# A change to a kernel

A Trainium2 kernel in raw Bass. Each change is traced through the code before it is run; then its result is given, and at the end why.

## The inputs

From the reference program:

~~~python
D_MODEL = 1024
BATCH = 1
SEQ = 256
DEPTH = 2
N_MIXERS = 2
DIFF_HEAD_DIM = 64
DIFF_HEADS = D_MODEL // (2 * DIFF_HEAD_DIM)
MOBA_HEAD_DIM = 64
MOBA_HEADS = D_MODEL // MOBA_HEAD_DIM
MOBA_BLOCK = 256
MOBA_TOPK = 3
Q_BLOCK = 128
MOBA_Q_CHUNK = 16
D_FF = 2816
N_EXPERTS = 8
TOP_K_EXPERTS = 2
D_EXPERT = 3584
NORM_EPS = 1e-6
SUBLN_EPS = 1e-5
N_DIFF_LAYERS = (DEPTH + 1) // 2
N_MOBA_LAYERS = DEPTH // 2
kernel_name = 'hybrid_diffattn_moba_moe_trunk'
_drawn_inputs = setup_inputs
def setup_inputs(seed: int = 0) -> dict:
    key = jax.random.key(seed)
    ks = jax.random.split(key, 18)
    D = D_MODEL
    nrm = jax.random.normal
    return {
        'x': nrm(ks[0], (BATCH, SEQ, D), jnp.float32),
        'norm_mix': 1.0 + 0.02 * nrm(ks[1], (DEPTH, D), jnp.float32),
        'norm_ffn': 1.0 + 0.02 * nrm(ks[2], (DEPTH, D), jnp.float32),
        'diff_w_qkv': nrm(ks[3], (N_DIFF_LAYERS, D, 3 * D), jnp.float32) * D ** -0.5,
        'diff_w_o': nrm(ks[4], (N_DIFF_LAYERS, D, D), jnp.float32) * D ** -0.5,
        'diff_lambda': 0.1 * nrm(ks[5], (N_DIFF_LAYERS, 4, DIFF_HEAD_DIM), jnp.float32),
        'diff_subln': 1.0 + 0.02 * nrm(ks[6], (N_DIFF_LAYERS, 2 * DIFF_HEAD_DIM), jnp.float32),
        'moba_w_qkv': nrm(ks[7], (N_MOBA_LAYERS, D, 3 * D), jnp.float32) * D ** -0.5,
        'moba_w_o': nrm(ks[8], (N_MOBA_LAYERS, D, D), jnp.float32) * D ** -0.5,
        'ffn_w_gate': nrm(ks[9], (N_DIFF_LAYERS, D, D_FF), jnp.float32) * D ** -0.5,
        'ffn_w_up': nrm(ks[10], (N_DIFF_LAYERS, D, D_FF), jnp.float32) * D ** -0.5,
        'ffn_w_down': nrm(ks[11], (N_DIFF_LAYERS, D_FF, D), jnp.float32) * D_FF ** -0.5,
        'moe_router': nrm(ks[12], (N_MOBA_LAYERS, D, N_EXPERTS), jnp.float32) * D ** -0.5,
        'moe_w_gate': nrm(ks[13], (N_MOBA_LAYERS, N_EXPERTS, D, D_EXPERT), jnp.float32) * D ** -0.5,
        'moe_w_up': nrm(ks[14], (N_MOBA_LAYERS, N_EXPERTS, D, D_EXPERT), jnp.float32) * D ** -0.5,
        'moe_w_down': nrm(ks[15], (N_MOBA_LAYERS, N_EXPERTS, D_EXPERT, D), jnp.float32) * D_EXPERT ** -0.5,
        'final_norm': 1.0 + 0.02 * nrm(ks[16], (D,), jnp.float32),
    }
def setup_inputs(seed=0):
    import zlib
    import numpy as np
    out = dict(_drawn_inputs(seed))
    spreads = {}
    factors = {}
    for name, (base, spread) in spreads.items():
        noise = np.random.default_rng([zlib.crc32(name.encode()), seed]).standard_normal(out[name].shape)
        drawn = base * np.exp(spread * noise) if base else spread * noise
        out[name] = __import__('jax').numpy.asarray(drawn.astype(out[name].dtype))
    for name, factor in factors.items():
        out[name] = (out[name] * factor).astype(out[name].dtype)
    return out
~~~

## The kernel

This version passes the check below. Parts that the changes do not touch are left out, as marked.

~~~python
import math
from contextlib import ExitStack
import numpy as np
import concourse.bass as bass
from concourse import mybir
F32 = mybir.dt.float32
F32R = mybir.dt.float32r
I32 = mybir.dt.int32
U32 = mybir.dt.uint32
ALU = mybir.AluOpType
ACT = mybir.ActivationFunctionType
AX = mybir.AxisListType
P = 128
GROUP = 512
RING = 7
HL = 12
AHEAD = 8
# ... lines 18 to 21 left out
def trunk(nc, x, norm_mix, norm_ffn, diff_w_qkv, diff_w_o, diff_lambda, diff_subln, moba_w_qkv, moba_w_o,
          ffn_w_gate, ffn_w_up, ffn_w_down, moe_router, moe_w_gate, moe_w_up, moe_w_down, final_norm, out):
    _, T, D = x.shape
    TB = T // P
    KD = D // P
    FF = ffn_w_gate.shape[2]
    E, DE = moe_w_gate.shape[1], moe_w_gate.shape[3]
    W = 512
    NF = -(-FF // W)
    NE = DE // W
    FBW = W // P
    PAIRS = D // P
    UNITS = PAIRS * TB
# ... lines 35 to 45 left out
    QKV = [("qk", 0), ("v", 0), ("qk", 1), ("qk", 2), ("v", 1), ("qk", 3)]
# ... lines 47 to 51 left out
        for kind, j in QKV:
# ... lines 53 to 100 left out
    MAX_ITEMS = E + 3
# ... lines 102 to 105 left out
    with ExitStack() as ctx:
        def sb(name, shape, dt=F32, stack=ctx):
            return stack.enter_context(nc.sbuf_tensor(name, shape, dt))
        def sem(name):
# ... lines 110 to 117 stand in the diff
            wlo.append(sb(f"wlo{slot}", [P, SLOT], F32R))
# ... lines 119 to 124 stand in the diff
        resT = sb("resT", [P, KD, T])
        rowbuf = sb("rowbuf", [P, TB, D])
        rt = sb("rt", [P, KD, E])
        ident = sb("ident", [P, P])
        ones = sb("ones", [P, P])
        before = sb("before", [P, P])
        slotno = sb("slotno", [P, P])
        gain_rows = sb("gain_rows", [40, P])
        gain_cols = sb("gain_cols", [P, 40])
        small = sb("small", [P, 16])
        ssq = sb("ssq", [P, 2, TB])
        rstd = sb("rstd", [P, 2, TB])
# ... lines 137 to 165 left out
        hid = hidT[:, 0:2, :].rearrange("p b n -> p (b n)")
        hhi = sb("hhi", [P, FBW, T], F32R)
        hlo = sb("hlo", [P, FBW, T], F32R)
        ihi = sb("ihi", [P, KD, P], F32R)
# ... lines 170 to 182 stand in the diff
        logitT = sb("logitT", [2 * E, T])
        count = pickT[:, :].rearrange("p (a t) -> p a t", a=2)
        chosen = sb("chosen", [P, 2, TB, E])
        member = sb("member", [P, TB, E], F32R)
        pos = sb("pos", [P, 3, E])
        over = sb("over", [P, 5 + E])
        over2 = sb("over2", [P, 2 + E])
        over4 = sb("over4", [P, 4 + E])
# ... lines 191 to 206 stand in the diff
        minus_one = sb("minus_one", [P, TB])
        euler = sb("euler", [P, TB])
# ... lines 209 to 211 left out
        psA = ctx.enter_context(nc.psum_tensor("psA", [P, 2, W], F32))
        psB = ctx.enter_context(nc.psum_tensor("psB", [P, 2, W], F32))
# ... lines 214 to 220 stand in the diff
        lam_in = sem("lam_in")
        gain_in = sem("gain_in")
# ... lines 223 to 229 left out
        scales_set = sem("scales_set")
# ... lines 231 to 236 left out
        sq_done = sem("sq_done")
        sq_added = sem("sq_added")
        norm_mm = sem("norm_mm")
        norm_eps = sem("norm_eps")
        norm_set = sem("norm_set")
# ... lines 242 to 274 left out
        block_added = sem("block_added")
        thi_done = sem("thi_done")
        tlo_done = sem("tlo_done")
        rowT_mm = sem("rowT_mm")
        rows_set = sem("rows_set")
# ... lines 280 to 291 stand in the diff
        gather_mm = sem("gather_mm")
# ... lines 293 to 295 left out
        scratch_set = sem("scratch_set")
        pairs_set = sem("pairs_set")
        pairs_out = sem("pairs_out")
        table_in = sem("table_in")
# ... lines 300 to 305 stand in the diff
        pickT_set = sem("pickT_set")
# ... lines 307 to 310 left out
        m_silu = sem("m_silu")
        m_hid = sem("m_hid")
# ... lines 313 to 319 left out
        block = ctx.enter_context(nc.Block())
# ... lines 321 to 330 stand in the diff
            return t[:, :, :].rearrange("p b n -> p (b n)")[:, 0:w * TB]
# ... lines 332 to 339 left out
        def f(ap):
            return ap.bitcast(F32)
# ... lines 342 to 349 left out
        def part_of(t, s, g, size=1):
            slot = t[s % RING]
# ... lines 352 to 380 left out
        GAIN_ROW = (0, 2 * KD, KD, 3 * KD)
        NORM_OF = {0: 0, 2: 1, 3: 2}
        ADDED = {2: 0, 3: 4}
        PARTS = [(half, tb) for half in range(2) for tb in range(TB)]
        def turned(b, q):
            if b == 0:
                return psY[:, q, :]
            return psA[:, q, :] if q < 2 else psY[:, q - 2, :]
        def raw_block(b, q):
# ... lines 390 to 404 stand in the diff
                sp.dma_start(rowbuf[:, tb, :], x[0, tb * P:(tb + 1) * P, :]).then_inc(x_in[tb], 16)
            for s, (src, groups) in enumerate(slots):
# ... lines 407 to 411 left out
                dst = ring[s % RING][:, 0:groups * GROUP]
                if s in paired:
                    dst = dst.rearrange("p (k a n) -> p k a n", a=2, n=T)
                    first = 0
                    if s == 0:
# ... lines 417 to 420 left out
                        first = 6
                    for a in range(2):
                        sp.dma_start(dst[:, first:, a, :], src[:, first:, a, :]).then_inc(slot_full[s % RING], 16)
                else:
                    dst = dst.rearrange("p (k n) -> p k n", n=src.shape[2])
# ... lines 426 to 432 left out
            def item(i, e):
                for j, (kind, c) in enumerate(item_slots):
                    r = (NS + j) % RING
                    if kind == "down":
                        src = moe_w_down[0][e, c * W:(c + 1) * W, :].rearrange("(g p) n -> p g n", p=P)
                    else:
                        w = moe_w_gate if kind == "gate" else moe_w_up
                        src = w[0][e, :, c * W:(c + 1) * W].rearrange("(k p) n -> p k n", p=P)
# ... lines 441 to 460 left out
        def _(act):
# ... lines 462 to 556 left out
            for layer in range(2):
# ... lines 558 to 568 left out
                for t in range(STEPS):
# ... lines 570 to 589 left out
                    for s in ends[layer][t]:
                        kind, j = QKV[s - s0]
# ... lines 592 to 630 left out
            nc.scalar.copy(rt_parts[:, :, 0:E], rt[:, :, :]).then_inc(rt_split, 1)
            nc.scalar.copy(ident_r[:, :], ident[:, :])
            nc.scalar.copy(count[:, 0, :], ones[:, :])
            nc.scalar.copy(count[:, 1, :], before[:, :]).then_inc(count_set, 1)
            def item_split(i, first, last):
                for m in range(first, last, 2):
                    j, g = m // GS, m % GS
                    if g == 0:
# ... lines 639 to 649 stand in the diff
                act.wait_ge(m_hidT, i * NE + (c + 1))
                nc.scalar.copy(hhi[:, :, place_of(c)], psB[:, 1, :].rearrange("p (b t) -> p b t", t=P)).then_inc(m_hhi, 1)
            def raw_hi(first, n):
# ... lines 653 to 666 stand in the diff
                act.wait_ge(block_added, 2 * q + 2)
# ... lines 668 to 675 left out
                raw_hi(k, 1)
# ... lines 677 to 697 stand in the diff
                act.wait_ge(gate_set, i + 1)
                act.wait_ge(y_stored, 16 * (i + 1))
                act.wait_ge(group_used, used_at(i, 0))
                nc.scalar.activation(out_row(0), psY[:, 0:2, :].rearrange("p b n -> p (b n)"), ACT.Copy,
                                     scale=gate_of_slot[:, 0:1]).then_inc(y_out, 1)
                done = AHEAD + 2
                for c in range(NE):
                    stop = GS * (item_slot["gate", c] + 1) + AHEAD
                    item_split(i, done, stop)
# ... lines 707 to 721 stand in the diff
                act.wait_ge(group_used, used_at(n, 4 * half - 4))
                nc.scalar.activation(yhi[:, half * W:(half + 1) * W], psY[:, half, :], ACT.Copy,
                                     scale=gate_of_slot[:, 0:1]).then_inc(yhi_done, 1)
            act.dma_start(gain, final_norm.partition_broadcast(P)).then_inc(gain_in, 16)
            for part, (half, tb) in enumerate(PARTS):
                act.wait_ge(add_done, part + 1)
# ... lines 728 to 731 left out
            for tb in range(TB):
                act.wait_ge(out_gained, tb + 1)
                part = out_row(tb)[:, 0:W]
                nc.scalar.activation(part, part, ACT.Copy, scale=rstd[:, 1, tb:tb + 1]).then_inc(out_first, 1)
        @block.gpsimd
        def _(pool):
            links = [0]
            def link(ins):
                links[0] += 1
                ins.then_inc(chain_pool, 1)
                pool.wait_ge(chain_pool, links[0])
# ... lines 743 to 767 left out
            nc.gpsimd.tensor_tensor(q_scale[:, 1, :], q_scale[:, 1, :], repeat(second_head[:, 0], 1, PAIRS),
                                    ALU.mult).then_inc(scales_set, 1)
            def root(norm, at):
                pool.wait_ge(norm_eps, norm + 1)
                nc.gpsimd.tensor_tensor(at, at, halfneg[:, 0:TB], ALU.pow).then_inc(norm_set, 1)
# ... lines 773 to 779 left out
                root(norm, rstd_all[:, T:T + TB])
# ... lines 781 to 787 stand in the diff
            nc.gpsimd.iota(pairs[:, :, :, 0], pattern=[[0, 2], [P, TB]], base=0, channel_multiplier=1,
# ... lines 789 to 791 left out
            pool.dma_start(x_rows[T:T + 1, :], f(yhi[0:1, :])).then_inc(scratch_set, 16)
            pool.dma_start(table_of.rearrange("(p b) c -> p (b c)", p=P),
                           table[:, :, :].rearrange("p b c -> p (b c)")).then_inc(scratch_set, 16)
            nc.gpsimd.memset(over[:, 0:5], 0.0)
            nc.gpsimd.memset(over2[:, 0:2], 0.0)
            nc.gpsimd.memset(over4[:, 0:4], 0.0)
# ... lines 798 to 805 stand in the diff
            link(tt(over4[:, 4:4 + E], over2[:, 2:2 + E], over2[:, 0:E], ALU.add))
# ... lines 807 to 815 stand in the diff
            link(tt(hit[:, :, :], hit[:, :, :], repeat(over[:, 5:5 + E], 1, 3), ALU.mult))
            link(tt(hit[:, :, :], hit[:, :, :], repeat(expert_no[:, :], 1, 3), ALU.mult))
            for w in (4, 2):
                link(tt(hit[:, :, 0:w], hit[:, :, 0:w], hit[:, :, w:2 * w], ALU.add))
            link(tt(extra_f[:, 1:4], hit[:, :, 0], hit[:, :, 1], ALU.add))
# ... lines 821 to 848 stand in the diff
                                                 pairs[:, a, tb, :], None).then_inc(pairs_out, 16)
            pool.wait_ge(pairs_out, 16 * 4)
            pool.dma_start(table[:, :, :], table_of.rearrange("(b p) c -> p b c", p=P)).then_inc(table_in, 16)
            pool.wait_ge(table_in, 16)
            n = n_items(pool)
            with pool.Fori(0, n) as i:
                pool.wait_ge(y_out, i + 1)
                nc.gpsimd.tensor_copy(gate_of_slot[:, :], table[:, bass.ds(i + 1, 1), 1]).then_inc(gate_set, 1)
                pool.wait_ge(gather_mm, 2 * i + 2)
                nc.gpsimd.tensor_copy(token_of[:, :], table[:, bass.ds(i + 2, 1), 0]).then_inc(token_set, 1)
                pool.wait_ge(table_in, 16)
# ... lines 860 to 865 stand in the diff
            link(tt(last_token[:, 1:2], last_token[:, 1:2], minus_block[:, :], ALU.add))
            for tb in range(TB):
                nc.gpsimd.tensor_scalar(pickT[:, tb * P:(tb + 1) * P], slotno[:, :], last_token[:, tb:tb + 1], None,
                                        ALU.is_equal).then_inc(pickT_set, 1)
            for a in range(2):
                if a:
                    pool.wait_ge(back_in, 16 * TB)
                for tb in range(TB):
                    nc.gpsimd.indirect_dma_start(rowbuf[:, tb, :], None, out_rows_of[:, :],
                                                 bass.IndirectOffsetOnAxis(row_of[:, a, tb:tb + 1], 0),
                                                 compute_op=ALU.add).then_inc(back_in, 16)
# ... lines 877 to 883 left out
        def _(dve):
            links = [0]
            def link(ins):
                links[0] += 1
                ins.then_inc(chain_dve, 1)
                dve.wait_ge(chain_dve, links[0])
# ... lines 890 to 899 left out
            def normed_lo(b, q):
                dve.wait_ge(xhi_done, 4 * b + q + 1)
                for a in range(2):
                    k, col = 2 * q + a, GAIN_ROW[NORM_OF[b]] + 2 * q + a
# ... lines 904 to 907 left out
            def heads_lo(b, first, last):
                for q in range(first, last):
                    bank = turned(b, q)
# ... lines 911 to 921 left out
            def add_squares(norm, q, part):
                dve.wait_ge(sq_done, 4 * norm + q + 1)
                if q >= 2:
                    dve.wait_ge(sq_added, 4 * norm + q - 1)
                nc.vector.tensor_tensor(sq_first, sq_first, part, ALU.add).then_inc(sq_added, 1)
            def sum_squares(norm):
                for q in range(1, KD // 2):
                    add_squares(norm, q, sq_next if norm else raw_sq[q])
                dve.wait_ge(sq_added, 4 * norm + 3)
                nc.vector.tensor_tensor(sq_next[:, 0:T], sq_first[:, 0:T], sq_first[:, T:2 * T], ALU.add).then_inc(sq_added, 1)
            def norm_column(norm):
                dve.wait_ge(norm_mm, norm + 1)
# ... lines 934 to 940 stand in the diff
                for tb in range(TB):
                    ins = nc.vector.tensor_scalar(hidT[:, 3, tb * P:(tb + 1) * P], ident[:, :],
                                                  rstd_all[:, T + tb:T + tb + 1], None, ALU.mult)
# ... lines 944 to 947 left out
            def copy_qk(layer, idx):
# ... lines 949 to 953 left out
                for a in range(2):
                    pair = 2 * j + a
# ... lines 956 to 991 left out
            def output_rows(layer, u):
                pair, tb = u // TB, u % TB
# ... lines 994 to 1131 left out
            def item_halve(i, first, last, step=4):
                for m in range(first, last, step):
                    j, g = m // GS, m % GS
                    dve.wait_ge(hi_done, used_at(i, m + step))
                    nc.vector.tensor_tensor(item_part(wlo, j, g, step), item_part(ring, j, g, step),
                                            f(hi_of(NG + m, step)), ALU.subtract).then_inc(lo_done, step)
            def raw_lo(first, n):
# ... lines 1139 to 1156 stand in the diff
            dve.wait_ge(block_done, 2)
            add_block(psB[:, 0, :], 2, block_added, 2)
# ... lines 1159 to 1161 left out
            for a in range(2):
                r = resT[:, 6 + a, :]
                nc.vector.tensor_tensor(r, psB[:, 1, a * T:(a + 1) * T], r, ALU.add).then_inc(block_added, 1)
# ... lines 1165 to 1229 stand in the diff
                    item_halve(i, done, stop, 4 if c else 2)
                    if c:
                        hidden_lo(i, c - 1)
                    done, stop = stop, GS * (item_slot["up", c] + 1) + AHEAD
# ... lines 1234 to 1247 stand in the diff
                nc.vector.scalar_tensor_tensor(out=ylo[:, ws], in0=psY[:, half, :], scalar=gate_of_slot[:, 0:1],
                                               in1=f(yhi[:, ws]), op0=ALU.mult, op1=ALU.subtract).then_inc(ylo_done, 1)
            dve.wait_ge(back_in, 16 * 2 * TB)
            for part, (half, tb) in enumerate(PARTS):
                dve.wait_ge(scatter_mm, part + 1)
                ps, r = psA[:, half, :] if tb else psY[:, 2 + half, :], rowbuf[:, tb, half * W:(half + 1) * W]
                nc.vector.tensor_tensor(r, ps, r, ALU.add).then_inc(add_done, 1)
# ... lines 1255 to 1264 left out
        def _(pe):
            mm = nc.tensor.matmul
# ... lines 1267 to 1403 left out
            def keep_clock(n, bank=None):
                for _ in range(n):
                    nc.tensor.transpose((psB[:, 1, :] if bank is None else bank)[:, 0:P], ident[:, :], ident[:, :])
# ... lines 1407 to 1485 left out
            for fb in range(4):
# ... lines 1487 to 1490 left out
                if fb == 3:
# ... lines 1492 to 1498 stand in the diff
                for k in range(first, last):
                    pe.wait_ge(tlo_done, k + 1)
                    for which in (0, 1):
                        ins = mm(psA[0:2 * E, 0, 0:T], rt_parts[:, k, :], T_part(which, k, 1),
                                 start=k == 0 and which == 0, stop=k == KD - 1 and which == 1)
# ... lines 1504 to 1546 stand in the diff
                    ins = nc.tensor.transpose(slot_bank(q)[:, (k % 4) * P:(k % 4 + 1) * P], slot_rows[:, k * P:(k + 1) * P],
                                              ident[:, :])
                ins.then_inc(gather_mm, 1)
            def hidden_turn(i, c):
                pe.wait_ge(m_hid, i * NE + (c + 1))
# ... lines 1552 to 1554 left out
            def item_slot_products(i, j):
                kind, c = item_slots[j]
# ... lines 1557 to 1562 left out
                for g in range(GS):
# ... lines 1564 to 1575 left out
                    if kind == "down":
                        half, k = divmod(g, FBW) if j == IS - 1 else (g % 2, g // 2)
                        ins = three(psY[:, half, :], hhi[:, k, place_of(c)], hlo[:, k, place_of(c)], wh, wl,
                                    c == 0 and k == 0, c == NE - 1 and k == FBW - 1)
                    else:
                        ps = (psA if kind == "gate" else psB)[:, 0, :]
# ... lines 1582 to 1594 stand in the diff
                    item_slot_products(i, j)
                    if kind == "gate" and c:
# ... lines 1597 to 1621 left out
~~~

## The check

Each version is built for the chip and then run in the instruction-level simulator with its race detector on. The run must end, and the outputs must be finite and agree with the reference within bounds. A version can fail by a data race, a semaphore race, a deadlock, NaN or inf, wrong values, a read of memory that it has not written, or a refusal by the build. The simulator fills memory that was never written with NaN and refuses most reads of bytes that still belong to an earlier tile.

## Change 1, to the kernel above

~~~diff
--- before.py
+++ after.py
@@ -110,8 +110,6 @@
             return ctx.enter_context(nc.semaphore(name))
         ring, wlo = [], []
         for slot in range(RING):
-            if slot == 3:
-                whi = sb("whi", [P, HL, GROUP], F32R)
             raw = ExitStack()
             ring.append(sb(f"ring{slot}", [P, SLOT], F32, raw))
             raw.close()
@@ -119,6 +117,7 @@
         items = ExitStack()
         slot_rows = sb("slot_rows", [P, D], F32, items)
         items.close()
+        whi = sb("whi", [P, HL, GROUP], F32R)
         expert_no = sb("expert_no", [P, E])
         xhi = sb("xhi", [P, KD, T], F32R)
         xlo = sb("xlo", [P, KD, T], F32R)
@@ -170,13 +169,14 @@
         ilo = sb("ilo", [P, KD, P], F32R)
         yhi = sb("yhi", [P, D], F32R)
         ylo = sb("ylo", [P, D], F32R)
-        pick = sb("pick", [P, TB, P], F32R)
+        pick = sb("pick", [P, TB, P])
         pickT = sb("pickT", [P, T], F32R)
-        eqA = sb("eqA", [P, TB, P])
+        sum_parts = sb("sum_parts", [2 * E, E])
+        first = sb("first", [P, TB])
+        rs_of_slot = sb("rs_of_slot", [P, 1])
         ident_r = sb("ident_r", [P, P], F32R)
         gate_of_slot = sb("gate_of_slot", [P, 1])
         rt_parts = sb("rt_parts", [P, KD, 2 * E], F32R)
-        logit = sb("logit", [P, TB, E])
         top = sb("top", [P, TB, E])
         top_at = sb("top_at", [P, TB, E], U32)
         top_atf = sb("top_atf", [P, TB, E])
@@ -191,16 +191,14 @@
         over_before = sb("over_before", [P, E])
         far = sb("far", [P, TB, E])
         jump = sb("jump", [P, E])
-        key_jump = sb("key_jump", [P, 2, TB])
         jump_base = sb("jump_base", [P, E])
         first_place = sb("first_place", [P, E])
         place = sb("place", [P, TB, E])
         taken = sb("taken", [P, 2, TB, E])
         hit = sb("hit", [P, 3, E])
-        key = sb("key", [P, 2, TB])
-        pairs = sb("pairs", [P, 2, TB, 2])
+        pairs = sb("pairs", [P, 2, TB, 3])
         row_of = sb("row_of", [P, 2, TB], U32)
-        table = sb("table", [P, MAX_ITEMS + 2, 2])
+        table = sb("table", [P, MAX_ITEMS + 2, 3])
         token_of = sb("token_of", [P, 1], U32)
         last_token = sb("last_token", [P, TB])
         minus_block = sb("minus_block", [P, 1])
@@ -214,7 +212,7 @@
         psY = ctx.enter_context(nc.psum_tensor("psY", [P, 4, W], F32))
         x_rows = nc.dram_tensor("x_rows", [T + 1, D], F32, kind="Internal").ap()
         out_rows_of = nc.dram_tensor("out_rows_of", [(MAX_ITEMS + 1) * P, D], F32, kind="Internal").ap()
-        table_of = nc.dram_tensor("table_of", [(MAX_ITEMS + 2) * P, 2], F32, kind="Internal").ap()
+        table_of = nc.dram_tensor("table_of", [(MAX_ITEMS + 2) * P, 3], F32, kind="Internal").ap()
         x_in = [sem(f"x_in{tb}") for tb in range(TB)]
         head_in = [sem(f"head_in{j}") for j in range(3)]
         gains_in = sem("gains_in")
@@ -280,12 +278,9 @@
         logit_mm = sem("logit_mm")
         logitT_out = sem("logitT_out")
         count_set = sem("count_set")
-        rowhi_done = sem("rowhi_done")
-        rowlo_done = sem("rowlo_done")
-        logit_half = sem("logit_half")
         member_set = sem("member_set")
         pos_mm = sem("pos_mm")
-        place_set = sem("place_set")
+        first_set = sem("first_set")
         pos_set = sem("pos_set")
         table_set = sem("table_set")
         pick_set = sem("pick_set")
@@ -300,6 +295,7 @@
         token_set = sem("token_set")
         slot_rows_in = sem("slot_rows_in")
         gate_set = sem("gate_set")
+        rs_set = sem("rs_set")
         y_out = sem("y_out")
         y_stored = sem("y_stored")
         back_in = sem("back_in")
@@ -321,10 +317,6 @@
         def repeat(ap, dim, n):
             layout = [list(d) for d in ap.ap]
             return bass.AP(ap.tensor, ap.offset, layout[:dim] + [[0, n]] + layout[dim:])
-        def half_rows(t, half):
-            return t[:, :, :].rearrange("p k t -> p (k t)").rearrange("p (b h n) -> p b h n", b=TB, n=W)[:, :, half, :]
-        def row_parts(t, tb):
-            return t[:, :, :].rearrange("p k t -> p (k t)")[:, tb * D:(tb + 1) * D]
         def place_of(c):
             return slice(c % 2 * P, c % 2 * P + P)
         def flat(t, w):
@@ -390,15 +382,15 @@
             return psY[:, q, :] if b == 0 else blocks(resT, 2 * q, 2)
         def four(ps):
             return ps[:, :, :].rearrange("p b (a t) -> p (b a) t", t=T)
-        def half_of(t, half):
-            return t[:, :, half * W:(half + 1) * W]
-        def half_of_bank(half):
-            return psY[:, 2 - 2 * half:4 - 2 * half, :]
+        def row_bank(half, tb):
+            return psY[:, tb, :] if half == 0 else (psY[:, 2, :], psB[:, 1, :])[tb]
         sq_first, sq_next = blocks(hidT, 0, 2), blocks(hidT, 2, 2)
         raw_sq = (sq_first, sq_next, rowbuf[:, 1, 0:W], rowbuf[:, 1, W:D])
-        SUMMED = 4 * 3 + 2
+        SUMMED = 4 * 3 + 3
         def slot_bank(q):
             return psY[:, 2 + q, :]
+        def first_bank(q):
+            return psA[:, 1, :] if q == 0 else slot_bank(q)
         @block.sync
         def _(sp):
             for tb in range(TB):
@@ -639,11 +631,11 @@
                         act.wait_ge(slot_full[(NS + j) % RING], slot_landed(i, j))
                     act.wait_ge(group_used, used_at(i, m + 2 - HL))
                     nc.scalar.copy(hi_of(NG + m, 2), item_part(ring, j, g, 2)).then_inc(hi_done, 2)
-            def gather_hi(i, q):
+            def gather_hi(i, q, bank):
                 act.wait_ge(gather_mm, 2 * i + (q + 1))
                 for a in range(4):
                     col = GAIN_ROW[3] + 4 * q + a
-                    ins = nc.scalar.activation(ihi[:, 4 * q + a, :], slot_bank(q)[:, a * P:(a + 1) * P], ACT.Copy,
+                    ins = nc.scalar.activation(ihi[:, 4 * q + a, :], bank[:, a * P:(a + 1) * P], ACT.Copy,
                                                scale=gain_cols[:, col:col + 1])
                 ins.then_inc(ihi_done, 1)
             def hidden_hi(i, c):
@@ -653,14 +645,6 @@
                 nc.scalar.copy(T_part(0, first, n), blocks(resT, first, n)).then_inc(thi_done, n)
             def raw_square(q):
                 nc.scalar.activation(raw_sq[q], blocks(resT, 2 * q, 2), ACT.Square, scale=D ** -0.5).then_inc(sq_done, 1)
-            def rows_out(half):
-                act.wait_ge(rowT_mm, 2 * half + 2)
-                nc.scalar.copy(half_of(rowbuf, half), half_of_bank(half)).then_inc(rows_set, 1)
-            def rows_hi(half):
-                act.wait_ge(rows_set, half + 1)
-                for tb in range(TB):
-                    nc.scalar.activation(half_rows(xhi, half)[:, tb, :], rowbuf[:, tb, half * W:(half + 1) * W],
-                                         ACT.Copy, scale=rstd[:, 0, tb:tb + 1]).then_inc(rowhi_done, 1)
             split_to(NG)
             item_split(0, 0, AHEAD - 2)
             for q in range(2):
@@ -677,21 +661,20 @@
             raw_square(3)
             act.wait_ge(logit_mm, 1)
             nc.scalar.copy(logitT[:, :], psA[0:2 * E, 0, 0:T]).then_inc(logitT_out, 1)
+            act.wait_ge(rowT_mm, TB)
+            act.wait_ge(sq_added, SUMMED - 1)
+            nc.scalar.copy(rowbuf[:, :, 0:W], psY[:, 0:TB, :]).then_inc(rows_set, 1)
+            nc.scalar.activation(small[:, 8:9], ones[:, 0:1], ACT.Silu)
+            act.wait_ge(pos_mm, 2)
+            nc.scalar.copy(pos[:, TB, :], psB[:, 0, 0:E]).then_inc(pos_set, 1)
+            act.wait_ge(first_set, 1)
+            nc.scalar.copy(pos[:, 0:TB, :], psA[:, 0, 0:TB * E].rearrange("p (b e) -> p b e", e=E)).then_inc(pos_set, 1)
             item_split(0, AHEAD - 2, AHEAD)
-            act.wait_ge(sq_added, SUMMED)
-            rows_out(0)
             act.wait_ge(zero_set, 1)
             act.dma_start(out_rows_of[E * P:(MAX_ITEMS + 1) * P, :].rearrange("(b p) n -> p b n", p=P),
                           repeat(f(yhi[:, :]), 1, MAX_ITEMS + 1 - E)).then_inc(y_stored, 16)
-            nc.scalar.activation(small[:, 8:9], ones[:, 0:1], ACT.Silu)
-            act.wait_ge(norm_set, 4)
-            rows_hi(0)
-            act.wait_ge(place_set, 1)
-            nc.scalar.copy(pos[:, :, :], psA[:, 0, 0:3 * E].rearrange("p (b e) -> p b e", e=E)).then_inc(pos_set, 1)
-            rows_out(1)
-            rows_hi(1)
             for q in range(2):
-                gather_hi(0, q)
+                gather_hi(0, q, first_bank(q))
             n = n_items(act)
             with act.Fori(0, n) as i:
                 item_split(i, AHEAD, AHEAD + 2)
@@ -707,15 +690,17 @@
                     done = stop
                     if c:
                         hidden_hi(i, c - 1)
+                    if c == 0:
+                        act.wait_ge(rs_set, i + 1)
                     act.wait_ge(group_used, used_at(i, stop - AHEAD))
-                    nc.scalar.activation(hid, psA[:, 0, :], ACT.Silu).then_inc(m_silu, 1)
+                    nc.scalar.activation(hid, psA[:, 0, :], ACT.Silu, scale=rs_of_slot[:, 0:1]).then_inc(m_silu, 1)
                 stop = LAST_TURN + AHEAD
                 item_split(i, done, stop)
                 hidden_hi(i, NE - 1)
-                gather_hi(i + 1, 0)
+                gather_hi(i + 1, 0, slot_bank(0))
                 item_split(i, stop, IG)
                 item_split(i + 1, 0, AHEAD // 2)
-                gather_hi(i + 1, 1)
+                gather_hi(i + 1, 1, slot_bank(1))
                 item_split(i + 1, AHEAD // 2, AHEAD)
             act.wait_ge(gate_set, n + 1)
             for half in range(2):
@@ -781,7 +766,7 @@
             pool.wait_ge(turn_done, 12)
             nc.gpsimd.memset(gate_of_slot[:, :], 0.0).then_inc(gate_set, 1)
             nc.gpsimd.memset(table[:, :, 0], float(T))
-            nc.gpsimd.memset(table[:, :, 1], 0.0)
+            nc.gpsimd.memset(table[:, :, 1:3], 0.0)
             nc.gpsimd.memset(minus_block[:, :], -float(P))
             nc.gpsimd.memset(minus_one[:, :], -1.0)
             nc.gpsimd.memset(euler[:, :], math.e)
@@ -798,8 +783,11 @@
             nc.gpsimd.tensor_scalar(first_place[:, :], expert_no[:, :], float(P), None, ALU.mult)
             nc.gpsimd.tensor_scalar(jump_base[:, :], expert_no[:, :], -float(P), float(P * (E - 1)), ALU.mult,
                                     ALU.add).then_inc(scales_set, 1)
+            tt = nc.gpsimd.tensor_tensor
+            tt(sum_parts[:, :], ident[0:2 * E, 0:E], ident[0:2 * E, E:2 * E], ALU.add).then_inc(scales_set, 1)
+            pool.wait_ge(sq_done, 4 * 3 + 2)
+            tt(raw_sq[0], raw_sq[0], raw_sq[1], ALU.add).then_inc(sq_added, 1)
             root(3, rstd[:, 0, :])
-            tt = nc.gpsimd.tensor_tensor
             pool.wait_ge(pos_set, 1)
             link(nc.gpsimd.tensor_scalar(over[:, 5:5 + E], pos[:, 2, :], float(P), None, ALU.is_gt))
             link(tt(over2[:, 2:2 + E], over[:, 4:4 + E], over[:, 3:3 + E], ALU.add))
@@ -807,9 +795,9 @@
             link(tt(over_before[:, :], over4[:, 4:4 + E], over4[:, 0:E], ALU.add))
             link(tt(extra_f[:, 0:1], over_before[:, E - 1:E], over[:, 4 + E:5 + E], ALU.add))
             nc.gpsimd.tensor_copy(extra[:, 0:1], extra_f[:, 0:1]).then_inc(table_set, 1)
-            pool.wait_ge(rowhi_done, 2 * TB)
+            pool.wait_ge(rows_set, 2)
             for tb in range(TB):
-                pool.dma_start(x_rows[tb * P:(tb + 1) * P, :], f(row_parts(xhi, tb))).then_inc(scratch_set, 16)
+                pool.dma_start(x_rows[tb * P:(tb + 1) * P, :], rowbuf[:, tb, :]).then_inc(scratch_set, 16)
             for s in range(3):
                 ins = nc.gpsimd.tensor_scalar(hit[:, s, :], over_before[:, :], float(s), None, ALU.is_equal)
             link(ins)
@@ -821,28 +809,26 @@
             nc.gpsimd.tensor_copy(extra[:, 1:4], extra_f[:, 1:4]).then_inc(table_set, 1)
             link(nc.gpsimd.tensor_scalar(jump[:, :], over_before[:, :], float(P), None, ALU.mult))
             link(tt(jump[:, :], jump[:, :], jump_base[:, :], ALU.add))
+            pool.wait_ge(pos_set, 2)
             link(nc.gpsimd.tensor_scalar(far[:, :, :], pos[:, 0:TB, :], float(P), None, ALU.is_ge))
             link(tt(far[:, :, :], far[:, :, :], repeat(jump[:, :], 1, TB), ALU.mult))
-            pool.wait_ge(pick_set, 2)
-            link(tt(taken[:, :, :, :], chosen[:, :, :, :], repeat(far[:, :, :], 1, 2), ALU.mult))
+            link(tt(place[:, :, :], pos[:, 0:TB, :], repeat(first_place[:, :], 1, TB), ALU.add))
+            link(tt(place[:, :, :], place[:, :, :], far[:, :, :], ALU.add))
+            link(tt(taken[:, :, :, :], chosen[:, :, :, :], repeat(place[:, :, :], 1, 2), ALU.mult))
             for w in (4, 2, 1):
                 link(tt(taken[:, :, :, 0:w], taken[:, :, :, 0:w], taken[:, :, :, w:2 * w], ALU.add))
-            link(tt(key_jump[:, :, :], key[:, :, :], taken[:, :, :, 0], ALU.add))
-            link(nc.gpsimd.tensor_scalar(key_jump[:, :, :], key_jump[:, :, :], float(P), None, ALU.add))
-            link(nc.gpsimd.tensor_copy(row_of[:, :, :], key_jump[:, :, :]))
+            link(nc.gpsimd.tensor_scalar(taken[:, :, :, 0], taken[:, :, :, 0], float(P), None, ALU.add))
+            link(nc.gpsimd.tensor_copy(row_of[:, :, :], taken[:, :, :, 0]))
+            for a in range(2):
+                nc.gpsimd.tensor_copy(pairs[:, a, :, 2], rstd[:, 0, :])
             link(tt(wtmp[:, 0, :], top[:, :, 1], top[:, :, 0], ALU.subtract))
             link(tt(wtmp[:, 0, :], wtmp[:, 0, :], rstd[:, 0, :], ALU.mult))
             link(tt(wtmp[:, 0, :], euler[:, :], wtmp[:, 0, :], ALU.pow))
             link(nc.gpsimd.tensor_scalar(wtmp[:, 1, :], wtmp[:, 0, :], 1.0, None, ALU.add))
             link(tt(pairs[:, 0, :, 1], wtmp[:, 1, :], minus_one[:, :], ALU.pow))
             tt(pairs[:, 1, :, 1], pairs[:, 0, :, 1], wtmp[:, 0, :], ALU.mult).then_inc(pairs_set, 1)
-            pool.wait_ge(rowlo_done, 2)
+            pool.wait_ge(pairs_set, 1)
             pool.wait_ge(scratch_set, 16 * 4)
-            for tb in range(TB):
-                pool.dma_start(x_rows[tb * P:(tb + 1) * P, :], f(row_parts(xlo, tb)),
-                               accum_op=ALU.add).then_inc(scratch_set, 16)
-            pool.wait_ge(pairs_set, 1)
-            pool.wait_ge(scratch_set, 16 * 6)
             for a in range(2):
                 for tb in range(TB):
                     nc.gpsimd.indirect_dma_start(table_of[:, :], bass.IndirectOffsetOnAxis(row_of[:, a, tb:tb + 1], 0),
@@ -860,6 +846,8 @@
                 pool.wait_ge(token_set, i + 1)
                 nc.gpsimd.indirect_dma_start(slot_rows[:, :], None, x_rows[:, :],
                                              bass.IndirectOffsetOnAxis(token_of[:, 0:1], 0)).then_inc(slot_rows_in, 16)
+                pool.wait_ge(m_hid, i * NE + NE)
+                nc.gpsimd.tensor_copy(rs_of_slot[:, :], table[:, bass.ds(i + 2, 1), 2]).then_inc(rs_set, 1)
             nc.gpsimd.tensor_copy(last_token[:, 0:1], table[:, bass.ds(n, 1), 0])
             link(nc.gpsimd.tensor_copy(last_token[:, 1:2], table[:, bass.ds(n, 1), 0]))
             pool.wait_ge(y_stored, 16 * (n + 1))
@@ -934,7 +922,7 @@
                 if norm < 3:
                     dst, src = rstd_all[:, T:T + TB], psY[:, 3, T:T + TB]
                 else:
-                    dst, src = rstd[:, 0, :], psB[:, 0, 0:TB * 64].rearrange("p (b n) -> p b n", n=64)[:, :, 0]
+                    dst, src = rstd[:, 0, :], psY[:, 3, 0:TB * 64].rearrange("p (b n) -> p b n", n=64)[:, :, 0]
                 nc.vector.tensor_scalar(dst, src, EPS, None, ALU.add).then_inc(norm_eps, 1)
             def norm_diagonals(norm):
                 dve.wait_ge(norm_set, norm + 1)
@@ -1139,18 +1127,11 @@
                 dve.wait_ge(thi_done, first + n)
                 nc.vector.tensor_tensor(T_part(1, first, n), blocks(resT, first, n), f(T_part(0, first, n)),
                                         ALU.subtract).then_inc(tlo_done, n)
-            def rows_lo(half):
-                for tb in range(TB):
-                    dve.wait_ge(rowhi_done, TB * half + (tb + 1))
-                    ins = nc.vector.scalar_tensor_tensor(
-                        out=half_rows(xlo, half)[:, tb, :], in0=rowbuf[:, tb, half * W:(half + 1) * W],
-                        scalar=rstd[:, 0, tb:tb + 1], in1=f(half_rows(xhi, half)[:, tb, :]), op0=ALU.mult, op1=ALU.subtract)
-                ins.then_inc(rowlo_done, 1)
             halve_to(NG)
             dve.wait_ge(rt_split, 1)
             nc.vector.tensor_tensor(rt_parts[:, :, E:2 * E], rt[:, :, :], f(rt_parts[:, :, 0:E]),
                                     ALU.subtract).then_inc(rt_split, 1)
-            item_halve(0, 0, AHEAD // 2, 2)
+            item_halve(0, 0, AHEAD - 2, 2)
             dve.wait_ge(block_done, 1)
             for q in range(2):
                 add_block(psA[:, q, :], q, block_added, 2)
@@ -1165,65 +1146,55 @@
             raw_lo(4, 2)
             for a in range(2):
                 raw_lo(6 + a, 1)
-            for q in range(2):
-                dve.wait_ge(sq_done, 4 * 3 + 2 * q + 2)
-                if q:
-                    dve.wait_ge(sq_added, SUMMED - 1)
-                nc.vector.tensor_tensor(raw_sq[q], raw_sq[2 * q], raw_sq[2 * q + 1], ALU.add).then_inc(sq_added, 1)
+            dve.wait_ge(sq_done, 4 * 3 + 4)
+            dve.wait_ge(sq_added, SUMMED - 2)
+            nc.vector.tensor_tensor(raw_sq[1], raw_sq[2], raw_sq[3], ALU.add).then_inc(sq_added, 1)
+            dve.wait_ge(sq_added, SUMMED - 1)
+            nc.vector.tensor_tensor(raw_sq[0], raw_sq[0], raw_sq[1], ALU.add).then_inc(sq_added, 1)
             dve.wait_ge(logit_mm, 2)
-            pair = psA[:, 1, 0:2 * TB * E].rearrange("p (b h e) -> p b h e", h=2, e=E)
-            nc.vector.tensor_copy(logit[:, :, :], pair[:, :, 0, :]).then_inc(logit_half, 1)
-            dve.wait_ge(logit_half, 1)
-            link(nc.vector.tensor_tensor(logit[:, :, :], pair[:, :, 1, :], logit[:, :, :], ALU.add))
             for tb in range(TB):
-                ins = nc.vector.max(top[:, tb, :], logit[:, tb, :])
+                ins = nc.vector.max(top[:, tb, :], psA[:, 1, tb * E:(tb + 1) * E])
             link(ins)
             for tb in range(TB):
-                ins = nc.vector.max_index(top_at[:, tb, :], top[:, tb, :], logit[:, tb, :])
+                ins = nc.vector.max_index(top_at[:, tb, :], top[:, tb, :], psA[:, 1, tb * E:(tb + 1) * E])
             link(ins)
             link(nc.vector.tensor_copy(top_atf[:, :, :], top_at[:, :, :]))
             link(nc.vector.tensor_tensor(chosen[:, :, :, :], repeat(repeat(expert_no[:, :], 1, TB), 1, 2),
                                          repeat(top_atf[:, :, 0:2].rearrange("p b a -> p a b"), 3, E), ALU.is_equal))
             nc.vector.tensor_tensor(member[:, :, :], chosen[:, 0, :, :], chosen[:, 1, :, :], ALU.add).then_inc(member_set, 1)
             norm_column(3)
-            dve.wait_ge(scales_set, 2)
+            dve.wait_ge(member_set, 1)
             dve.wait_ge(pos_mm, 1)
-            nc.vector.tensor_tensor(place[:, :, :], psA[:, 0, 0:TB * E].rearrange("p (b e) -> p b e", e=E),
-                                    repeat(first_place[:, :], 1, TB), ALU.add).then_inc(place_set, 1)
-            dve.wait_ge(place_set, 1)
-            link(nc.vector.tensor_tensor(taken[:, :, :, :], chosen[:, :, :, :], repeat(place[:, :, :], 1, 2), ALU.mult))
-            link(nc.vector.tensor_reduce(out=key[:, :, :], in_=taken[:, :, :, :], axis=AX.X, op=ALU.add))
-            def first_one_hots():
-                for tb in range(TB):
-                    ins = nc.vector.tensor_scalar(eqA[:, tb, :], slotno[:, :], key[:, 0, tb:tb + 1], None, ALU.is_equal)
-                ins.then_inc(pick_set, 1)
-            def one_hots():
-                dve.wait_ge(pick_set, 1)
-                for tb in range(TB):
-                    ins = nc.vector.scalar_tensor_tensor(
-                        out=pick[:, tb, :], in0=slotno[:, :], scalar=key[:, 1, tb:tb + 1], in1=eqA[:, tb, :],
-                        op0=ALU.is_equal, op1=ALU.add)
-                ins.then_inc(pick_set, 1)
-            def gather_lo(i, q):
+            nc.vector.scalar_tensor_tensor(
+                out=first[:, :], in0=psA[:, 0, 0:TB * E].rearrange("p (b e) -> p b e", e=E)[:, :, 0], scalar=1.0,
+                in1=f(member[:, :, 0]), op0=ALU.add, op1=ALU.mult).then_inc(first_set, 1)
+            dve.wait_ge(first_set, 1)
+            for tb in range(TB):
+                nc.vector.tensor_scalar(pick[:, tb, :], slotno[:, :], first[:, tb:tb + 1], -1.0, ALU.subtract,
+                                        ALU.is_equal).then_inc(pick_set, 1)
+            dve.wait_ge(sq_added, SUMMED)
+            for tb in range(TB):
+                dve.wait_ge(rowT_mm, TB + tb + 1)
+                ins = nc.vector.tensor_copy(rowbuf[:, tb, W:D], row_bank(1, tb))
+            ins.then_inc(rows_set, 1)
+            def gather_lo(i, q, bank):
                 dve.wait_ge(ihi_done, 2 * i + (q + 1))
                 for a in range(4):
                     k, col = 4 * q + a, GAIN_ROW[3] + 4 * q + a
                     nc.vector.scalar_tensor_tensor(
-                        out=ilo[:, k, :], in0=slot_bank(q)[:, a * P:(a + 1) * P], scalar=gain_cols[:, col:col + 1],
+                        out=ilo[:, k, :], in0=bank[:, a * P:(a + 1) * P], scalar=gain_cols[:, col:col + 1],
                         in1=f(ihi[:, k, :]), op0=ALU.mult, op1=ALU.subtract).then_inc(ilo_done, 1)
             def hidden_lo(i, c):
                 dve.wait_ge(m_hhi, i * NE + (c + 1))
                 nc.vector.tensor_tensor(hlo[:, :, place_of(c)], psB[:, 1, :].rearrange("p (b t) -> p b t", t=P),
                                         f(hhi[:, :, place_of(c)]), ALU.subtract).then_inc(m_hlo, 1)
-            first_one_hots()
-            one_hots()
-            rows_lo(0)
-            rows_lo(1)
-            gather_lo(0, 0)
+            dve.wait_ge(norm_mm, 5)
+            nc.vector.tensor_copy(rs_of_slot[:, :], psB[:, 0, T:T + 1]).then_inc(rs_set, 1)
+            gather_lo(0, 0, first_bank(0))
             n = n_items(dve)
             with dve.Fori(0, n) as i:
-                gather_lo(i, 1)
-                item_halve(i, AHEAD // 2, AHEAD, 2)
+                gather_lo(i, 1, slot_bank(1))
+                item_halve(i, AHEAD - 2, AHEAD, 2)
                 done = AHEAD
                 for c in range(NE):
                     stop = GS * (item_slot["gate", c] + 1) + AHEAD
@@ -1234,14 +1205,18 @@
                     item_halve(i, done, stop)
                     done = stop
                     dve.wait_ge(m_silu, i * NE + (c + 1))
+                    if c == 0:
+                        dve.wait_ge(rs_set, i + 1)
                     dve.wait_ge(group_used, used_at(i, stop - AHEAD))
-                    nc.vector.tensor_tensor(hid, psB[:, 0, :], hid, ALU.mult).then_inc(m_hid, 1)
+                    nc.vector.scalar_tensor_tensor(out=hid, in0=psB[:, 0, :], scalar=rs_of_slot[:, 0:1], in1=hid,
+                                                   op0=ALU.mult, op1=ALU.mult).then_inc(m_hid, 1)
                 stop = LAST_TURN + AHEAD
                 item_halve(i, done, stop)
                 hidden_lo(i, NE - 1)
-                gather_lo(i + 1, 0)
+                gather_lo(i + 1, 0, slot_bank(0))
                 item_halve(i, stop, IG)
                 item_halve(i + 1, 0, AHEAD // 2)
+                item_halve(i + 1, AHEAD // 2, AHEAD - 2, 2)
             for half in range(2):
                 ws = slice(half * W, (half + 1) * W)
                 dve.wait_ge(yhi_done, half + 1)
@@ -1492,7 +1467,7 @@
                     ins.then_inc(group_used, 5)
             def turn_rows(half, tb):
                 for k in range(4 * half, 4 * half + 4):
-                    ins = nc.tensor.transpose(half_of_bank(half)[:, tb, k % 4 * P:(k % 4 + 1) * P],
+                    ins = nc.tensor.transpose(row_bank(half, tb)[:, k % 4 * P:(k % 4 + 1) * P],
                                               resT[:, k, tb * P:(tb + 1) * P], ident[:, :])
                 ins.then_inc(rowT_mm, 1)
             def logits(first, last):
@@ -1504,43 +1479,37 @@
                 return ins
             pe.wait_ge(rt_split, 2)
             logits(0, 4)
-            keep_clock(4, psA[:, 1, :])
+            turn_rows(0, 0)
             logits(4, KD).then_inc(logit_mm, 1)
-            for tb in range(TB):
-                turn_rows(0, tb)
+            turn_rows(0, 1)
+            pe.wait_ge(scales_set, 3)
             pe.wait_ge(logitT_out, 1)
             for tb in range(TB):
-                ins = nc.tensor.transpose(psA[:, 1, 2 * tb * E:2 * (tb + 1) * E], logitT[:, tb * P:(tb + 1) * P],
-                                          ident[0:2 * E, 0:2 * E])
+                ins = mm(psA[:, 1, tb * E:(tb + 1) * E], logitT[:, tb * P:(tb + 1) * P], sum_parts[:, :], start=True, stop=True)
             ins.then_inc(logit_mm, 1)
+            for tb in range(TB):
+                turn_rows(1, tb)
             pe.wait_ge(sq_added, SUMMED)
-            for q in range(2):
-                for tb in range(TB):
-                    for a in range(2):
-                        ins = mm(psB[:, 0, tb * 64:(tb + 1) * 64], raw_sq[q][:, a * T + tb * P:a * T + (tb + 1) * P], ones[:, 0:64],
-                                 start=q == 0 and tb == 0 and a == 0, stop=q == 1 and a == 1, skip_group_check=True)
+            for tb in range(TB):
+                for a in range(2):
+                    ins = mm(psY[:, 3, tb * 64:(tb + 1) * 64], raw_sq[0][:, a * T + tb * P:a * T + (tb + 1) * P], ones[:, 0:64],
+                             start=a == 0, stop=a == 1)
             ins.then_inc(norm_mm, 1)
             pe.wait_ge(count_set, 1)
             pe.wait_ge(member_set, 1)
             mm(psA[:, 0, 0:E], count[:, 1, :], member[:, 0, :], start=True, stop=True)
             mm(psA[:, 0, E:2 * E], count[:, 1, :], member[:, 1, :], start=True, stop=False)
-            mm(psA[:, 0, E:2 * E], count[:, 0, :], member[:, 0, :], start=False, stop=True)
-            mm(psA[:, 0, 2 * E:3 * E], count[:, 0, :], member[:, 0, :], start=True, stop=False)
-            mm(psA[:, 0, 2 * E:3 * E], count[:, 0, :], member[:, 1, :], start=False, stop=True).then_inc(pos_mm, 1)
-            for tb in range(TB):
-                turn_rows(1, tb)
-            rows_hi = xhi[:, :, :].rearrange("p k t -> p (k t)")
-            rows_lo = xlo[:, :, :].rearrange("p k t -> p (k t)")
-            def gather_part(q, part):
-                rows_ = (rows_hi, rows_lo)[part]
+            mm(psA[:, 0, E:2 * E], count[:, 0, :], member[:, 0, :], start=False, stop=True).then_inc(pos_mm, 1)
+            mm(psB[:, 0, 0:E], count[:, 0, :], member[:, 0, :], start=True, stop=False)
+            mm(psB[:, 0, 0:E], count[:, 0, :], member[:, 1, :], start=False, stop=True).then_inc(pos_mm, 1)
+            def gather_first(q):
                 for tb in range(TB):
+                    if q == 0:
+                        pe.wait_ge(pick_set, tb + 1)
                     for k in range(4 * q, 4 * q + 4):
-                        ins = mm(slot_bank(q)[:, (k % 4) * P:(k % 4 + 1) * P],
-                                 rows_[:, tb * D + k * P:tb * D + (k + 1) * P], pick[:, tb, :],
-                                 start=part == 0 and tb == 0 and k % 4 == 0, stop=part == 1 and tb == TB - 1,
-                                 skip_group_check=True)
-                if part:
-                    ins.then_inc(gather_mm, 1)
+                        ins = mm(first_bank(q)[:, (k % 4) * P:(k % 4 + 1) * P], rowbuf[:, tb, k * P:(k + 1) * P], pick[:, tb, :],
+                                 start=tb == 0 and k % 4 == 0, stop=tb == TB - 1, skip_group_check=True)
+                ins.then_inc(gather_mm, 1)
             def turn_slots(i, q):
                 pe.wait_ge(slot_rows_in, 16 * i)
                 for k in range(4 * q, 4 * q + 4):
@@ -1582,13 +1551,16 @@
                         ins = three(ps, ihi[:, g, :], ilo[:, g, :], wh, wl, g == 0, g == KD - 1)
                     if g % 2:
                         ins.then_inc(group_used, 2)
-            keep_clock(9)
-            pe.wait_ge(pick_set, 2)
-            for q in range(2):
-                pe.wait_ge(rowhi_done, TB * (q + 1))
-                gather_part(q, 0)
-                pe.wait_ge(rowlo_done, q + 1)
-                gather_part(q, 1)
+            pe.wait_ge(rows_set, 1)
+            gather_first(0)
+            pe.wait_ge(norm_set, 4)
+            pe.wait_ge(pos_set, 2)
+            for tb in range(TB):
+                ins = mm(psB[:, 0, T:T + 1], pick[:, tb, :], rstd[:, 0, tb:tb + 1], start=tb == 0, stop=tb == TB - 1)
+            ins.then_inc(norm_mm, 1)
+            pe.wait_ge(rows_set, 2)
+            gather_first(1)
+            pe.wait_ge(rs_set, 1)
             n = n_items(pe)
             with pe.Fori(0, n) as i:
                 for j, (kind, c) in enumerate(item_slots):
~~~

### Trace

1. Hunks in order.
- `whi` leaves the ring loop and is allocated right after `items.close()`.
- `pick` becomes F32. `sum_parts`, `first` and `rs_of_slot` are new. `eqA`, `logit`, `key` and `key_jump` go. `pairs`, `table` and `table_of` grow to three columns.
- Semaphores `rowhi_done`, `rowlo_done`, `logit_half` and `place_set` go; `first_set` and `rs_set` come.
- `row_bank` and `first_bank` name new PSUM banks; `SUMMED` becomes 15.
- ACT: the first half of the rows is copied to `rowbuf` with `rows_set`, the two `pos` copies follow, and Silu is scaled by `rs_of_slot`.
- Pool: builds `sum_parts`, adds one square, computes places, stores plain rows and sets `rs_of_slot` per item.
- DVE: `norm_column(3)` reads psY bank 3; `max` reads PSUM; `first` and `pick` are made; the second half of the rows is copied with `rows_set`; `hid` is scaled.
- PE: sums logits through `sum_parts`, turns rows into new banks, gathers from `rowbuf`, and makes a matmul of `rstd`.

2. Space and operand rules. `eqA` (1 KiB) and small tensors go, and a few hundred bytes come, so no sum is needed. `pick` and `rowbuf` are both F32 in `gather_first`. `first` is made from one PSUM input and one SBUF input, and `hid` likewise, within VectorE's limit of one PSUM tensor input. The new Pool operations name only SBUF tensors. Nothing here is illegal.

3. Square sums. The three earlier norms leave `sq_added` at 12. Pool waits for `sq_done` 14, adds `raw_sq[1]` into `raw_sq[0]`, giving 13. DVE waits for `SUMMED - 2` = 13, adds into `raw_sq[1]`, giving 14, waits for 14, and adds into `raw_sq[0]`, giving 15. Two engines increment this semaphore, but DVE's first new increment stands behind Pool's by a wait. The chain is ordered. PE waits for 15 and reads only `raw_sq[0]`.

4. `rowbuf` reuse. `raw_sq[2]` and `raw_sq[3]` lie in `rowbuf[:, 1, :]`. ACT writes columns 0:512 after `act.wait_ge(sq_added, SUMMED - 1)`, when DVE has finished reading both. DVE writes columns 512:1024 after 15. No overlap with the squares remains.

5. Logits and selection. PE waits for `scales_set` 3: `first_place`/`jump_base` end with one of the counts and `sum_parts` gives the third. DVE lost its own wait for `scales_set` 2, yet reads `expert_no`. DVE's `wait_ge(logit_mm, 2)` follows PE's wait for 3, and that follows Pool's work, so the read is covered. `pick` tests `slotno - first == -1`; for place p of a chosen token `first` is p+1, and for a token not chosen it is 0, which no slot number matches. Values hold for expert 0.

6. PSUM banks before the loop.
- psA bank 0 is read by DVE for `first`, and ACT waits for `first_set` before reading it, so the two readers do not collide.
- psB bank 0 gets the totals; PE waits for `pos_set` 2 before putting the `rstd` product there.
- psY bank 3 holds the norm; `gather_first(1)` comes after `norm_set` 4, which follows DVE's read.
- psA bank 1 is rewritten by `gather_first(0)` only after `pick_set` 1, behind DVE's linked `max` and `max_index`.

7. `rs_set`. DVE gives 1 before the loop. Pool gives i+2 after `pool.wait_ge(m_hid, i * NE + NE)`, which DVE increments later in its own program. The two sources are ordered. The same wait also protects `rs_of_slot` from the item's last Silu and product.

8. `rows_set`: two engines now increment it. ACT: `nc.scalar.copy(rowbuf[:, :, 0:W], psY[:, 0:TB, :]).then_inc(rows_set, 1)`. DVE: `ins = nc.vector.tensor_copy(rowbuf[:, tb, W:D], row_bank(1, tb))` and then `ins.then_inc(rows_set, 1)`. PE waits `pe.wait_ge(rows_set, 1)` and then reads columns 0:512, which ACT writes. Can DVE's increment be the one that meets this wait?

9. What stands before DVE's increment:
- `sq_added` 15 is DVE's own increment.
- `rowT_mm` 3 and 4 come from PE's `turn_rows(1, tb)`, and PE reaches these after `logitT_out` 1. ACT gives that before its row copy, so it does not prove the copy.
- `logit_mm` 2 and `pos_mm` 1 come from PE, which waits only for `count_set`, `member_set` and `sq_added` in between.
- `norm_mm` 4 comes from PE after `sq_added` 15.
- `first_set` and `pick_set` are DVE's own.
No link in the chain passes through ACT's row copy. With ACT slow between `logitT_out` and the copy, DVE can bring `rows_set` from 0 to 1.

10. Consequence. PE's wait for 1 can then pass on the wrong increment, and `gather_first(0)` reads columns 0:512 of `rowbuf` while ACT may still be writing them. The earlier kernel had both increments of `rows_set` on ACT, in one queue. Pool's wait for 2, and PE's later wait for 2, need both increments and are sound. The engines run in parallel and synchronise only through semaphores, as the Trainium skill's architecture page states, so the usual speed of ACT is no ordering. This is an ambiguous wait.

11. `whi` and `slot_rows`. `raw.close()` is followed by the allocation of `wlo` of the same SLOT columns, the pattern by which freed bytes are reused. `slot_rows` takes 1024 × 4 = 4096 bytes, is freed, and the next allocation is now `whi`, 12 × 512 × 4 = 24576 bytes. Its first two groups, 2 × 2048 bytes, would be those of `slot_rows`. Formerly `expert_no` and the start of `xhi` followed there, both finished with before the loop.

12. Item 0 by hand. Pool issues the indirect gather into `slot_rows` after `gather_mm` 2 and `token_set` 1. `item_split` meanwhile fills `hi_of` in a ring of HL = 12, limited only by `used_at(i, m + 2 - HL)`, so groups 0 and 1 are refilled repeatedly during an item. Nothing orders those copies against the DMA. This is a second fault, a data race, met only when the loop begins.

13. Remaining places. `pairs` column 2 is copied from `rstd` after `root(3)`; Pool's ensuing link and `pairs_set` waits lie before the scatter. The four `scratch_set` increments of 16 (zero row, table, two rows) match `16 * 4`. The `first_bank(0)` reads by ACT and DVE see psA bank 1, which the printed loop lines do not write. No hang appears.

14. Weighing. The `rows_set` wait comes before the item loop and is ambiguous in every schedule, since nothing orders the two increments. The overlap of `whi` with `slot_rows` comes later, inside the loop. The forecast is that the race detector first reports the semaphore race on `rows_set`; a data race is the next likeliest report.

Verdict before the run: it fails with a semaphore race (chance of passing: 4 in 100).

### Result

The version failed with a semaphore race.

~~~text
SemaphoreRace: DVE (I-2849) increments semaphore 170:rows_set from 1 to 2 and is not ordered after PE (I-7302)'s wait for it >= 1, which can be met by Activation (I-1212) (incremented it to 1) and also by this update: on hardware the wait may pass after either.
~~~

## Trying a fix

Step 8 found it: DVE (I-2849)'s increment of `rows_set` is unordered against PE (I-7302)'s wait for 1, which Activation (I-1212) should meet. A DVE wait for 1 supplies the order. The `whi` overlap of steps 11 and 12 is mended by allocating `whi` ahead of `slot_rows`.

~~~diff
--- before.py
+++ after.py
@@ -115,8 +115,8 @@
             raw.close()
             wlo.append(sb(f"wlo{slot}", [P, SLOT], F32R))
+        whi = sb("whi", [P, HL, GROUP], F32R)
         items = ExitStack()
         slot_rows = sb("slot_rows", [P, D], F32, items)
         items.close()
-        whi = sb("whi", [P, HL, GROUP], F32R)
         expert_no = sb("expert_no", [P, E])
         xhi = sb("xhi", [P, KD, T], F32R)
@@ -1174,4 +1174,5 @@
                                         ALU.is_equal).then_inc(pick_set, 1)
             dve.wait_ge(sq_added, SUMMED)
+            dve.wait_ge(rows_set, 1)
             for tb in range(TB):
                 dve.wait_ge(rowT_mm, TB + tb + 1)
~~~

DVE's increment now follows Activation's, so only the row copy can meet the wait for 1. No cycle arises: that copy needs `rowT_mm` 2 and `sq_added` 14, both given without the new wait. Moving `whi` leaves the space total alone and puts `slot_rows` over `expert_no` and the start of `xhi` again, as before the change. A fault that rests on left-out lines remains possible. Chance of passing: 85 in 100.

The patched version passed the check.

The run confirms that the patched version passes, though it was not run on a chip. The patch cures the fault but orders more than needed: `dve.wait_ge(rows_set, 1)` stands before both DVE copies, whose columns 512:1024 do not need ACT's copy, so their overlap with it is given up. No run tested the `whi` hunk alone, so neither that overlap nor its mending is proven.

## Why change 1 failed

A wait for a count is met by whichever increments arrive. An increment that the wait did not count and that could also meet it is safe only if it is ordered after the wait or after the increments that the wait counted; DVE's was ordered after neither.

Before the change both increments stood on ACT in program order, so the count 1 could only mean the first half of the rows.

On a chip the values could come out wrong (not run): engines order only through semaphores, as the Trainium skill's architecture page says. If DVE came first, PE could read columns 0:512 before ACT had written them.

The trace in hindsight. Steps 8 and 9 decided it.

Step 2 is false in "a few hundred bytes come": 32 + 8 + 4 + 16 + 52 = 112 bytes per partition, unpadded. Step 12 is false in "limited only by `used_at(i, m + 2 - HL)`": the same function also waits on `slot_full` with `slot_landed(i, j)`.

The second fault that steps 11 and 12 forecast, `whi` over `slot_rows`, was reported by no run. It rests partly on left-out lines (`hi_of`) and on the allocator's reuse of freed bytes. The patched version allocates `whi` before `slot_rows`, so it lacks that overlap. The results settle the doubt over `rows_set` only.

To carry over. When a change leaves a semaphore with increments from more than one source, check for each wait below the full count that every increment it does not count is ordered after the wait, or after the increments that it does count, by following the waits back.
